# A change to a kernel

A Trainium2 kernel in raw Bass. Each change is traced through the code before it is run; then its result is given, and at the end why.

## The inputs

From the reference program:

~~~python
D_MODEL = 4096
BATCH = 1
SEQ = 256
DEPTH = 1
D_MIX = D_MODEL
MLSTM_WIDTH = D_MIX // 2
MLSTM_HEADS = 4
MLSTM_V_DIM = MLSTM_WIDTH // MLSTM_HEADS
MLSTM_QK_DIM = MLSTM_V_DIM // 2
MLSTM_QK_WIDTH = MLSTM_HEADS * MLSTM_QK_DIM
MLSTM_CHUNK = 64
CONV_WIDTH = 4
NSA_WIDTH = D_MIX - MLSTM_WIDTH
NSA_HEAD_DIM = 128
NSA_HEADS = NSA_WIDTH // NSA_HEAD_DIM
NSA_KV_GROUPS = 4
NSA_HPG = NSA_HEADS // NSA_KV_GROUPS
NSA_KV_WIDTH = NSA_KV_GROUPS * NSA_HEAD_DIM
CMP_BLOCK = 32
CMP_STRIDE = 16
SLC_BLOCK = 64
SLC_TOP_N = 16
WINDOW = 512
QUERY_BLOCK = 64
FORCE_BONUS = 1000.0
REL_BUCKETS = 32
REL_MAX_EXACT = REL_BUCKETS // 2
REL_MAX_DISTANCE = 1024
RMS_EPS = 1e-6
NEG_LOGIT = -1e30
SPLIT_SIZES = (
    MLSTM_QK_WIDTH, MLSTM_QK_WIDTH, MLSTM_WIDTH, MLSTM_WIDTH, MLSTM_WIDTH,
    MLSTM_HEADS, MLSTM_HEADS,
    NSA_WIDTH,
    NSA_KV_WIDTH, NSA_KV_WIDTH,
    NSA_KV_WIDTH, NSA_KV_WIDTH,
    NSA_KV_WIDTH, NSA_KV_WIDTH,
    3 * NSA_HEADS,
    NSA_WIDTH,
)
def setup_inputs(seed: int = 0) -> dict:
    key = jax.random.key(seed)
    ks = jax.random.split(key, 16)
    nrm = jax.random.normal
    f32 = jnp.float32
    return {
        "x": nrm(ks[0], (BATCH, SEQ, D_MODEL), f32),
        "norm_gain": 1.0 + 0.02 * nrm(ks[1], (D_MODEL,), f32),
        "w_in": nrm(ks[2], (D_MODEL, IN_COLS), f32) * D_MODEL ** -0.5,
        "w_conv": nrm(ks[3], (CONV_WIDTH, 2 * MLSTM_QK_WIDTH), f32) * CONV_WIDTH ** -0.5,
        "b_igate": 0.1 * nrm(ks[4], (MLSTM_HEADS,), f32),
        "b_fgate": 3.0 + 0.5 * nrm(ks[5], (MLSTM_HEADS,), f32),
        "mlstm_norm_gain": 1.0 + 0.02 * nrm(ks[6], (MLSTM_WIDTH,), f32),
        "cmp_k_pos": 0.1 * nrm(ks[7], (CMP_BLOCK, NSA_HEAD_DIM), f32),
        "cmp_k_w1": nrm(ks[8], (CMP_BLOCK, NSA_HEAD_DIM, NSA_HEAD_DIM), f32) * (CMP_BLOCK * NSA_HEAD_DIM) ** -0.5,
        "cmp_k_w2": nrm(ks[9], (NSA_HEAD_DIM, NSA_HEAD_DIM), f32) * NSA_HEAD_DIM ** -0.5,
        "cmp_v_pos": 0.1 * nrm(ks[10], (CMP_BLOCK, NSA_HEAD_DIM), f32),
        "cmp_v_w1": nrm(ks[11], (CMP_BLOCK, NSA_HEAD_DIM, NSA_HEAD_DIM), f32) * (CMP_BLOCK * NSA_HEAD_DIM) ** -0.5,
        "cmp_v_w2": nrm(ks[12], (NSA_HEAD_DIM, NSA_HEAD_DIM), f32) * NSA_HEAD_DIM ** -0.5,
        "rel_bias": 0.5 * nrm(ks[13], (REL_BUCKETS, NSA_HEADS), f32),
        "w_out": nrm(ks[14], (D_MIX, D_MODEL), f32) * D_MIX ** -0.5,
        "final_norm_gain": 1.0 + 0.02 * nrm(ks[15], (D_MODEL,), f32),
    }
def setup_inputs(seed=0):
    import zlib
    import numpy as np
    out = dict(_drawn_inputs(seed))
    spreads = {}
    factors = {'norm_gain': 3.787,
     'b_igate': 8.0,
     'mlstm_norm_gain': 7.184,
     'cmp_k_pos': 8.0,
     'cmp_k_w1': 2.716,
     'cmp_k_w2': 2.771,
     'cmp_v_pos': 5.289,
     'final_norm_gain': 2.826}
    for name, (base, spread) in spreads.items():
        noise = np.random.default_rng([zlib.crc32(name.encode()), seed]).standard_normal(out[name].shape)
        drawn = base * np.exp(spread * noise) if base else spread * noise
        out[name] = jnp.asarray(drawn.astype(out[name].dtype))
    for name, factor in factors.items():
        out[name] = (out[name] * factor).astype(out[name].dtype)
    return out
~~~

## The kernel

This version passes the check below. Parts that the changes do not touch are left out, as marked.

~~~python
import math
from contextlib import ExitStack
import numpy as np
import concourse.bass as bass
from concourse import mybir
F32 = mybir.dt.float32
F32R = mybir.dt.float32r
ALU = mybir.AluOpType
ACT = mybir.ActivationFunctionType
AX = mybir.AxisListType.X
P = 128
T = 256
TT = T // P
D = 4096
KT_IN = D // P
BW = 512
PAIRS = KT_IN // 2
RING = 4
LOADED = 32
LOOKAHEAD = 3
HEADS_M, QK_M, V_M = 4, 256, 512
GROUPS, HPG, DH = 4, 4, 128
HEADS_A = GROUPS * HPG
N_CMP, CMP_L, CMP_S = 15, 32, 16
BUCKETS = 32
EPS = 1e-6
NEG = -1e30
# ... lines 28 to 33 left out
N_IF, N_GATE = 2 * HEADS_M, 3 * HEADS_A
N_SMALL = N_IF + N_GATE
B_KV, B_Q0, B_NSA, B_MLSTM, B_OUT = 0, 6, 7, 15, 30
# ... lines 37 to 42 left out
def mixed_block():
    steps, extras = [], list(range(EXTRA))
    for c in range(PAIRS):
        if c % 2 == 1 or c >= 2 * SMALL_PAIRS:
            steps.append((extras.pop(0), None))
        steps.append((None, c))
# ... lines 49 to 65 stand in the diff
    def enter(self, i, per):
# ... lines 67 to 72 left out
        return v if self.i is None else self.i * self.per + v
# ... lines 74 to 80 stand in the diff
            return ctx.enter_context(nc.sbuf_tensor(name, [parts, cols], dt))
        def sem(name):
            return ctx.enter_context(nc.semaphore(name))
# ... lines 84 to 93 left out
        lhs_hi = sb("lhs_hi", KT_IN * T, F32R)[:, :].rearrange("p (k t) -> p k t", t=T)
# ... lines 95 to 104 left out
        lhs_lo = nc.alloc_sbuf_tensor_at("lhs_lo", [P, KT_IN * T], F32R, offset=lhs_lo_start)[
# ... lines 106 to 109 left out
        w_split = sb("w_split", 2 * RING * 2 * BW, F32R)[:, :].rearrange("p (s c) -> p s c", s=2)
        w_hi, w_lo = w_split[:, 0], w_split[:, 1]
# ... lines 112 to 124 stand in the diff
                for j, part in enumerate(("hi", "lo"))] for i, kind in enumerate("kv")]
# ... lines 126 to 129 left out
        Z = 32
        stage = at("stage", Z, TT * BW)[:, :].rearrange("p (a c) -> p a c", a=TT)
        ebuf = at("ebuf", Z + 4, TT * BW)[:, :].rearrange("p (a c) -> p a c", a=TT)
        gate_buf = at("gate_buf", Z + 8, TT * BW)[:, :].rearrange("p (a c) -> p a c", a=TT)
        toe = at("toe", Z + 12, HPG * T)
        v_split = at("v_split", Z + 16, 2 * 2 * TT * BW, F32R)[:, :].rearrange(
            "p (s j a c) -> p s j a c", s=2, j=2, a=TT)
        v_hi, v_lo = v_split[:, 0], v_split[:, 1]
# ... lines 138 to 149 stand in the diff
        conv_in = at("conv_in", Z + 16, 4 * PADT)[:, :].rearrange("p (c t) -> p c t", t=PADT)
# ... lines 151 to 168 left out
        hid_e = at("hid_e", Z + 40.5, 2 * 64)
# ... lines 170 to 180 stand in the diff
        w2, b_if = const["w2"], const["b_if"]
        bias_c = const["bias_c"].rearrange("p (a n h) -> p a n h", a=TT, h=HEADS_A)
# ... lines 183 to 201 left out
        acc = [[bank("acc_a0"), bank("acc_a1")], [bank("acc_b0"), bank("acc_b1")]]
# ... lines 203 to 208 stand in the diff
        half_in = sem("half_in")
# ... lines 210 to 212 left out
        consts_in = sem("consts_in")
# ... lines 214 to 223 left out
        pre_pe, pre_dve, pre_act, pre_pool = [sem(f"pre_{e}") for e in ("pe", "dve", "act", "pool")]
        ht_ready = sem("ht_ready")
        ht_hi = sem("ht_hi")
        ht_lo = sem("ht_lo")
# ... lines 228 to 233 left out
        s_ready = sem("s_ready")
# ... lines 235 to 238 left out
        pt_hi_done = sem("pt_hi_done")
        pt_lo_done = sem("pt_lo_done")
        o_ready = sem("o_ready")
        o_done = sem("o_done")
# ... lines 243 to 248 stand in the diff
        nm_done = sem("nm_done")
# ... lines 250 to 270 left out
        ym_done = sem("ym_done")
# ... lines 272 to 285 left out
        Y_COLS = D // 4
        LAST = (N_OUT - 1) * BW
        XC = 512
        T_CK, T_CV, T_SK, T_WK, T_AQ, T_MQK = 0, 1, 2, 3, 4, 8
# ... lines 290 to 295 left out
        def _(sp):
# ... lines 297 to 319 left out
            sp.dma_start(slot_of(0, 0, 1), w_all[0:P, 0:BW]).then_inc(half_in, 16)
# ... lines 321 to 331 left out
            fetch_xt(6)
# ... lines 333 to 338 stand in the diff
                fetch_x(i)
# ... lines 340 to 347 left out
            for t, done in enumerate((y0_done, y1_done)):
                for i in range(4):
                    cols = slice(i * Y_COLS, (i + 1) * Y_COLS)
                    sp.wait_ge(done, i + 1)
                    if (t, i) == (0, 3):
                        sp.wait_ge(y0_last, 1)
                    sp.dma_start(y_dram[:, t, cols], res[:, t, cols]).then_inc(stored, 16)
            sp.wait_ge(stored, 2 * 4 * 16)
        @block.tensor
        def _(pe):
            extra = 0
            def passes(dst, a, b, start, stop):
                pe.matmul(dst, a[0], b[0], start=start, stop=False)
                pe.matmul(dst, a[0], b[1], start=False, stop=False)
                return pe.matmul(dst, a[1], b[0], start=False, stop=stop)
            def two_products(dst, n, a, both, start, stop):
                pe.matmul(dst[:, 0:2 * n], a[0], both, start=start, stop=False)
                return pe.matmul(dst[:, 0:n], a[1], both[:, 0], start=False, stop=stop)
# ... lines 366 to 389 left out
            def transpose_stage(event, b):
                pe.wait_ge(acc0_free, b + 1)
                pe.wait_ge(acc1_free, b + 1)
                if not isinstance(event, int) or event > 0:
                    pe.wait_ge(tr_lo, event)
                for cc in range(4):
                    for t in range(TT):
                        o = (cc % 2) * T + t * P
                        last = pe.transpose((bv, bx)[cc // 2][:, o:o + P],
                                            stage[:, t, cc * P:(cc + 1) * P], ident)
                last.then_inc(tr_done, 1)
# ... lines 401 to 403 left out
            def early_pair(c):
# ... lines 405 to 427 left out
                pe.wait_ge(ht_hi, c)
# ... lines 429 to 431 left out
                pe.wait_ge(ht_lo, c + 1)
# ... lines 433 to 439 left out
                early_pair(c)
# ... lines 441 to 447 stand in the diff
                    for k in range(SMALL_K):
                        kk = i * SMALL_K + k
                        col = (q % RING) * 2 * BW + k * N_SMALL
# ... lines 451 to 455 left out
            def compressor_pair(q, j, i):
                for m in range(CMP_PL):
                    at_ = i * CMP_PL + m
                    cols = slice((q % RING) * 2 * BW, (q % RING + 1) * 2 * BW)
# ... lines 460 to 542 left out
            stream(5, 1, {1: [window_key_block]})
# ... lines 544 to 554 stand in the diff
                            for m in (k_hi, k_lo)]
                    passes(halves(bx)[:, :, 0:n], q, keys, True, True)
# ... lines 557 to 599 stand in the diff
                    last = pe.matmul((by, bz)[i // 4][:, (i % 4) * P:(i % 4 + 1) * P],
# ... lines 601 to 630 left out
            def head(h, blocks, last={}):
                pieces = head_pieces(h)
# ... lines 633 to 661 stand in the diff
                pair(B_OUT + 1, c, 1, ((acc0_free, B_OUT), (acc1_free, B_OUT)))
# ... lines 663 to 681 left out
        def _(act):
            chain = Count()
            extra = 0
            def link(ins):
                chain.n += 1
                ins.then_inc(act_chain, 1)
                act.wait_ge(act_chain, chain.value())
# ... lines 689 to 712 left out
            def transposed(event, dst):
                act.wait_ge(tr_done, event + 1)
                act.activation(dst(0), tiles(bv[:, :]), ACT.Copy)
                act.activation(dst(1), tiles(bx[:, :]), ACT.Copy).then_inc(tr_hi, 1)
            def staged_values(b, dst):
                act.wait_ge(acc1_free, b + 1)
                act.wait_ge(acc0_free, b + 1)
                act.activation(dst, stage[:, :, :], ACT.Copy).then_inc(v_split_hi, 1)
            act.wait_ge(warm_set, 1)
            act.activation(spare[:, 1:2], warm[:, 0:1].bitcast(F32), ACT.Copy)
            def first_hi(c):
# ... lines 724 to 726 left out
                for kk in (2 * c, 2 * c + 1):
                    last = act.activation(lhs_hi[:, kk, :], x_t[:, kk, :], ACT.Copy,
# ... lines 729 to 736 stand in the diff
                                          ACT.Copy, scale=gain_mix[:, kk:kk + 1])
                last.then_inc(ht_hi, 1)
            act.wait_ge(half_in, 16)
            act.activation(w_hi[:, 0:BW], w_raw[:, 0:BW], ACT.Copy).then_inc(half_hi, 1)
            act.wait_ge(w_loaded[0], LOADED)
            act.activation(w_hi[:, BW:2 * BW], w_raw[:, BW:2 * BW], ACT.Copy).then_inc(hi_done, 1)
# ... lines 743 to 746 left out
            for c in range(PAIRS):
# ... lines 748 to 750 left out
                if c >= PAIRS - 8:
                    i, t = divmod(c - (PAIRS - 8), 2)
                    act.wait_ge(x_in[2 * i], 16)
# ... lines 754 to 760 stand in the diff
            act.dma_start(toe[:, :], toe_bias[:, 0:HPG * T]).then_inc(toe_in, 16)
            def positions_hi():
                act.activation(cin[0][0][:, GROUPS * T:], pos_t[:, 0:CMP_L], ACT.Copy)
                act.activation(cin[1][0][:, GROUPS * T:], pos_t[:, CMP_L:2 * CMP_L], ACT.Copy
                               ).then_inc(pre_act, 1)
# ... lines 766 to 769 left out
            def small_exponentials():
                act.wait_ge(pre_dve, 4)
                act.activation(g_sig[:, :, :], small[:, :, N_IF:], ACT.Exp, scale=-1.0
                               ).then_inc(pre_act, 1)
                link(act.activation(log_f[:, :, :], f_abs[:, :, :], ACT.Exp, scale=-1.0))
                act.activation(log_f[:, :, :], log_f[:, :, :], ACT.Ln, bias=1.0
                               ).then_inc(pre_act, 1)
            def hidden_exponentials():
                act.wait_ge(pre_dve, 5)
                act.activation(hid_e[:, :], hid[:, :], ACT.Exp, scale=-1.0).then_inc(pre_act, 1)
# ... lines 780 to 786 stand in the diff
                               ).then_inc(pre_act, 1)
# ... lines 788 to 807 left out
            act.wait_ge(v_split_lo, 2)
# ... lines 809 to 815 stand in the diff
                        act.activation(halves(lg)[:, b, 0:n], halves(lg)[:, b, 0:n], ACT.Exp,
                                       bias=nmax[:, 1 + b:2 + b], accum_out=rsum[:, 1 + b:2 + b])
# ... lines 818 to 828 stand in the diff
                def gate_exp():
                    act.wait_ge(acc1_free, 2 * g + (B_NSA + 1))
                    act.wait_ge(acc0_free, 2 * g + (B_NSA + 1))
                    act.activation(ebuf[:, :, :], gate_buf[:, :, :], ACT.Exp, scale=-1.0
                                   ).then_inc(az_e, 1)
                def next_bias():
                    act.wait_ge(l_done, g * UNITS + UNITS)
                    act.dma_start(toe[:, :], toe_bias[:, bass.ds((g + 1) * HPG * T, HPG * T)]
                                  ).then_inc(toe_in, 16)
                entries = [(2, lambda: transposed(g + T_AQ, lambda i: q_hi[:, 2 * i:2 * i + 2, :])),
                           (16, take_gate), (17, gate_exp)]
                for u in range(UNITS):
# ... lines 841 to 846 stand in the diff
            def group(g, last=False):
                b, pieces = 2 * g + B_NSA, group_pieces(g, last)
                for n in range(2):
                    stream(b + n, {s - n * PAIRS: f for s, f in pieces.items()
                                   if n * PAIRS <= s < (n + 1) * PAIRS}, first=True)
                act.wait_ge(tr_done, g + (T_AQ + 1))
                take(b + 1, 0, stage[:, 0, :])
# ... lines 854 to 902 left out
            def head(h, blocks, last={}):
                b, pieces = 4 * h + B_MLSTM, head_pieces(h)
                pieces[3] = {1: [lambda: silu_gate(h)]}
                for c, late in last.items():
                    pieces[2].setdefault(c, []).extend(late)
                stage_free = ((tr_done, h + (T_MQK + 1)), (v_split_lo, h + 3), None,
                              (mz_done, h + 1))
                for n in range(blocks):
                    stream(b + n, pieces.get(n))
                    if stage_free[n] is not None:
                        act.wait_ge(*stage_free[n])
                    take(b + n, 1 - n % 2, stage[:, 0, :])
# ... lines 915 to 964 left out
        def _(dve):
            chain = Count()
            extra = 0
            def link(ins):
                chain.n += 1
                ins.then_inc(dve_chain, 1)
                dve.wait_ge(dve_chain, chain.value())
# ... lines 972 to 1006 left out
            def sigmoid(ready, buf, done, slots):
                flat_buf = flat(buf)
                def piece(i):
                    if i == 0:
                        dve.wait_ge(*ready)
                        link(dve.tensor_scalar(flat_buf, flat_buf, 1.0, None, ALU.add))
                    part = flat_buf[:, i * 256:(i + 1) * 256]
                    last = dve.reciprocal(part, part)
                    if i == 3:
                        last.then_inc(done, 1)
                return [(n, lambda i=i: piece(i)) for i, n in enumerate(slots)]
# ... lines 1018 to 1023 left out
            def first_lo(c):
                if c == 0:
                    dve.wait_ge(first_x_hi, 1)
                else:
                    dve.wait_ge(ht_hi, c)
                for kk in (2 * c, 2 * c + 1):
                    last = dve.scalar_tensor_tensor(
                        lhs_lo[:, kk, :], x_t[:, kk, :], gain_t[:, kk:kk + 1],
                        lhs_hi[:, kk, :].bitcast(F32), ALU.mult, ALU.subtract)
# ... lines 1033 to 1038 stand in the diff
                        lhs_lo[:, kk, :], (by, bz)[c % 2][:, k * T:(k + 1) * T],
                        gain_mix[:, kk:kk + 1], lhs_hi[:, kk, :].bitcast(F32), ALU.mult,
                        ALU.subtract)
                last.then_inc(ht_lo, 1)
# ... lines 1043 to 1049 left out
            dve.tensor_tensor(w_lo[:, 0:BW], w_raw[:, 0:BW], w_hi[:, 0:BW].bitcast(F32),
                              ALU.subtract).then_inc(half_lo, 1)
            dve.wait_ge(hi_done, 1)
            dve.tensor_tensor(w_lo[:, BW:2 * BW], w_raw[:, BW:2 * BW],
                              w_hi[:, BW:2 * BW].bitcast(F32), ALU.subtract).then_inc(lo_done, 1)
# ... lines 1055 to 1058 left out
            for c in range(PAIRS):
# ... lines 1060 to 1066 stand in the diff
            take(0, 0, stage[:, 1, :])
            def positions_lo():
                dve.wait_ge(pre_act, 2)
# ... lines 1070 to 1100 left out
            def hidden():
# ... lines 1102 to 1115 left out
                for j in range(2):
                    last = dve.tensor_scalar(hid[:, j * 64:(j + 1) * 64],
                                             hid[:, j * 64:(j + 1) * 64], hid_b[:, j:j + 1], None,
# ... lines 1119 to 1124 stand in the diff
                dve.scalar_tensor_tensor(log_f[:, :, :], small[:, :, HEADS_M:N_IF], 0.0,
# ... lines 1126 to 1129 left out
            def decay_columns():
                dve.wait_ge(pre_pe, 3)
                link(dve.tensor_copy(f_cum[:, :, :], bx[:, 0:8].rearrange("p (a h) -> p a h", a=TT)))
                dve.tensor_tensor(a_col[:, :, :], small[:, :, 0:HEADS_M], f_cum[:, :, :],
                                  ALU.subtract).then_inc(pre_dve, 1)
# ... lines 1135 to 1142 stand in the diff
                dve.tensor_tensor_scan(m_row[:, :], a_row[:, :], a_row[:, :], 0.0, ALU.max,
# ... lines 1144 to 1170 left out
            dve.wait_ge(v_split_lo, 2)
# ... lines 1172 to 1178 stand in the diff
                        dve.wait_ge(toe_in, g * 16 + 16)
                    dve.wait_ge(s_ready, g * UNITS + u + 1)
# ... lines 1181 to 1189 left out
                    link(dve.scalar_tensor_tensor(lg_c, by[:, NP16:NP16 + N_CMP], DH ** -0.5, lg_c,
                                                  ALU.mult, ALU.add))
# ... lines 1192 to 1205 stand in the diff
                    link(dve.reciprocal(coef[:, :], rsum[:, :]))
                    link(dve.tensor_tensor(coef[:, :], coef[:, :], flat(g_sig)[
                        :, bass.ds(3 * (g * HPG + hh) + t * N_GATE, 3)], ALU.mult))
                    for b in range(2):
                        dve.tensor_scalar(halves(lg)[:, b, 0:n], halves(lg)[:, b, 0:n],
                                          coef[:, 1 + b:2 + b], None, ALU.mult)
                    dve.scalar_tensor_tensor(lg[:, 512:512 + N_CMP], lg[:, 512:512 + N_CMP],
# ... lines 1213 to 1234 stand in the diff
            def group(g):
                b, pieces = 2 * g + B_NSA, group_pieces(g)
                for n in range(2):
                    stream(b + n, {s - n * PAIRS: f for s, f in pieces.items()
                                   if n * PAIRS <= s < (n + 1) * PAIRS}, first=True)
                dve.wait_ge(tr_done, g + (T_AQ + 1))
                take(b + 1, 0, stage[:, 1, :])
# ... lines 1242 to 1244 left out
            chain.leave(GROUPS - 1)
# ... lines 1246 to 1251 stand in the diff
                for i, bk in enumerate((by, bz)):
# ... lines 1253 to 1332 left out
            def head(h, blocks, last={}):
                b, pieces = 4 * h + B_MLSTM, head_pieces(h)
                for c, late in last.items():
                    pieces[2].setdefault(c, []).extend(late)
                pieces[3] = piece_map(*silu_gate(h), (8, lambda: head_output(h)))
                stage_free = ((tr_done, h + (T_MQK + 1)), (v_split_lo, h + 3), (mo_e, h + 1),
                              (mz_done, h + 1))
                for n in range(blocks):
                    stream(b + n, pieces.get(n))
                    dve.wait_ge(*stage_free[n])
                    take(b + n, 1 - n % 2, stage[:, 1, :])
# ... lines 1344 to 1398 left out
        def _(pool):
            chain = Count()
            def link(ins):
                chain.n += 1
                ins.then_inc(pool_chain, 1)
                pool.wait_ge(pool_chain, chain.value())
# ... lines 1405 to 1408 left out
            rsqrt_mean(rstd[:, :], ss[:, :], D, m_half[:, :]).then_inc(pre_pool, 1)
            pool.memset(gate_buf[:, 0, 0:1], 0.0).then_inc(az_free, 1)
# ... lines 1411 to 1413 left out
            def group(g):
# ... lines 1415 to 1424 stand in the diff
            def head(h):
                pool.wait_ge(conv_r, h + 1)
                pool.tensor_tensor(qk[:, :, :], qk[:, :, :], qk_sig, ALU.mult
                                   ).then_inc(qk_done, 1)
                pool.wait_ge(ssm_done, h + 1)
                link(pool.tensor_tensor(hr[:, :], ssm[:, :], eps_m[:, :], ALU.add))
                link(pool.tensor_tensor(hr[:, :], hr[:, :], inv_m[:, :], ALU.mult))
                pool.tensor_tensor(hr[:, :], hr[:, :], m_half[:, :], ALU.pow).then_inc(hr_done, 1)
                pool.wait_ge(mz_r, h + 1)
                pool.tensor_tensor(gate_buf[:, :, :], stage[:, :, :], ebuf[:, :, :], ALU.mult
                                   ).then_inc(mz_done, 1)
# ... lines 1436 to 1441 left out
            with pool.Fori(0, N_OUT - 1) as n:
                pool.wait_ge(sq_done, n + 1)
                for t in range(TT):
                    dst = res[:, t, bass.ds(n * BW, BW)]
                    last = pool.tensor_tensor(dst, dst, gain_f[:, bass.ds(n * BW, BW)], ALU.mult)
                last.then_inc(gained, 1)
            for t in range(TT):
# ... lines 1449 to 1455 stand in the diff
    exact = BUCKETS // 2
# ... lines 1457 to 1460 left out
def constants(mlstm_norm_gain, cmp_k_pos, cmp_v_pos, w_conv, cmp_k_w2, cmp_v_w2, b_igate, b_fgate,
              rel_bias):
    s, t = np.arange(P)[:, None], np.arange(P)[None, :]
    tri = (s <= t).astype(np.float32)
# ... lines 1465 to 1468 left out
    bias_c = np.where((dist >= 0)[:, :, None], rel_bias[buckets(dist)], np.float32(NEG))
    found = dict(
        ident=np.eye(P, dtype=np.float32), tri=tri,
        diag_mask=np.where(tri > 0, np.float32(0), np.float32(NEG)),
        cmp_01=by_token((dist >= 0).astype(np.float32)),
        gain_mix=np.concatenate([np.ones((P, KT_IN // 2), np.float32),
                                 mlstm_norm_gain.reshape(KT_IN // 2, P).T], axis=1),
        pos=np.concatenate([cmp_k_pos.T, cmp_v_pos.T], axis=1),
        conv=w_conv.reshape(4, 16, P).transpose(2, 1, 0).reshape(P, 64),
# ... lines 1478 to 1485 stand in the diff
    return toe.transpose(0, 2, 1).reshape(P, HEADS_A * T).astype(np.float32)
def weight_stream(w_in, w_out, cmp_k_w1, cmp_v_w1):
    def block(w, col, order=range(PAIRS)):
# ... lines 1489 to 1492 left out
    def extra(i):
        found = np.zeros((P, 2 * BW), w_in.dtype)
# ... lines 1495 to 1514 left out
        for col in (C_MV, C_MO, C_MZ):
# ... lines 1516 to 1519 left out
def kernel(x, norm_gain, w_in, w_conv, b_igate, b_fgate, mlstm_norm_gain,
# ... lines 1521 to 1524 left out
    (x, norm_gain, w_conv, b_igate, b_fgate, mlstm_norm_gain, cmp_k_pos, cmp_v_pos, cmp_k_w2,
# ... lines 1526 to 1538 stand in the diff
    for name, a in arrays.items():
        a = np.ascontiguousarray(a)
        feed[f"in_{name}"] = a
        args.append(nc.dram_tensor(f"in_{name}", a.shape, mybir.dt.from_np(a.dtype),
# ... lines 1543 to 1547 left out
~~~

## The check

Each version is built for the chip and then run in the instruction-level simulator with its race detector on. The run must end, and the outputs must be finite and agree with the reference within bounds. A version can fail by a data race, a semaphore race, a deadlock, NaN or inf, wrong values, a read of memory that it has not written, or a refusal by the build. The simulator fills memory that was never written with NaN and refuses most reads of bytes that still belong to an earlier tile. The race detector takes semaphore waits and drains, with what follows from them, as order. Queue order serves between TensorE's matmuls and transposes, except in the row-tile case below; on another engine it does not order a compute instruction's write after an earlier compute instruction's read, whatever the distance. It also counts as data races, when nothing orders them, two engines on one PSUM bank and 32-partition quadrant, reads included; two matmuls from different row tiles of one tiling mode into one bank and quadrant; and two Pool instructions in which different Q7 cores both read or both write the same 16 partitions, the cores being counted from each operand's start partition. A wait on an engine's compute instruction covers its earlier compute instructions. Most reads of SBUF or PSUM bytes last written under another tensor's name are refused, padding included.

## Change 1, to the kernel above

~~~diff
--- before.py
+++ after.py
@@ -49,17 +49,25 @@
     assert not extras
     return [(MIXED * PAIRS + j, *step) for j, step in enumerate(steps)]
 UNIT0, UNIT_STEP, UNITS = 3, 3, HPG * TT
+GATE_T = 30
 TOE = 383
 NP16 = 16
 CHUNKS = T // CMP_S
 CIN = GROUPS * T + CMP_L
 ROWS = CIN // CMP_S
 MIX_EARLY, MIX_LATE = PAIRS - 2, 11
+MIX_M = PAIRS // 2
 WARM = 8
 XT_CHUNKS = ((0, 2), (2, 4), (4, 6), (6, 8), (8, 12), (12, 16), (16, 24), (24, 32))
-CONST_COLS = (("ident", P), ("tri", P), ("diag_mask", P), ("cmp_01", TT * N_CMP),
-              ("gain_mix", KT_IN), ("pos", 2 * CMP_L), ("conv", 16 * 4), ("w2", 2 * P),
-              ("b_if", N_IF), ("bias_c", TT * N_CMP * HEADS_A))
+EARLY_COLS = (("tri", P), ("pos", 2 * CMP_L), ("w2", 2 * P), ("b_if", N_IF))
+CONST_COLS = (("ident", P), ("diag_mask", P), ("cmp_01", TT * N_CMP), ("gain_mix", KT_IN),
+              ("conv", 16 * 4), ("bias_c", TT * N_CMP * HEADS_A))
+UNIT_ORDER = [(hh, 1) for hh in range(HPG)] + [(hh, 0) for hh in range(HPG)]
+BATCHES = ((1, (0, 1), 1), (1, (2, 3), 3), (0, (0, 1, 2, 3), 7))
+STACK = 32
+STACKED = 2 * STACK + N_CMP
+def batch_of(u):
+    return next(j for j, (_, _, last) in enumerate(BATCHES) if u <= last)
 class Count:
     def __init__(self):
         self.base, self.n, self.i, self.per = 0, 0, None, 0
@@ -74,7 +82,7 @@
 def flat(ap):
     return ap.rearrange("p a b -> p (a b)")
 def hybrid_layer(nc, x, x_cols_first, w_all, final_norm_gain,
-                 consts, toe_bias, out):
+                 consts, early_consts, toe_bias, out):
     ctx = ExitStack()
     with ctx:
         def sb(name, cols, dt=F32, parts=P):
@@ -112,13 +120,13 @@
         w_raw = sb("w_raw", RING * 2 * BW)
         KIB = 1024
         arena_start = (nc.sbuf_base + 31) // 32 * 32
-        sb("arena", (32 * KIB + 55552) // 4)
+        sb("arena", (32 + 56) * KIB // 4 + KIB // 16)
         def at(name, kib, cols, dt=F32, parts=P):
             return nc.alloc_sbuf_tensor_at(name, [parts, cols], dt,
                                            offset=arena_start + int(kib * KIB))
         wide = at("wide", 0, TT * D)
         x_nat = wide[:, :].rearrange("p (a d) -> p a d", a=TT)
-        mix_a = wide[:, 0:D].rearrange("p (a c) -> p a c", a=TT)
+        mix_t = wide[:, 0:D].rearrange("p (k t) -> p k t", t=T)
         mix_m = wide[:, D:2 * D].rearrange("p (a c) -> p a c", a=TT)
         res = x_nat
         cin = [[at(f"cmp_{kind}_{part}", (2 * i + j) * 5.5, CIN, F32R)[:, :]
@@ -138,12 +146,9 @@
         q_hi, q_lo = [at(n, Z + 32 + 4 * i, HPG * T, F32R)[:, :].rearrange(
             "p (h t) -> p h t", t=T) for i, n in enumerate(("q_hi", "q_lo"))]
         lgs = [at(f"lg{i}", Z + 40 + 2.0625 * i, 512 + NP16) for i in range(2)]
-        pt_hi, pt_lo = [at(n, Z + 44.25 + 2 * i, 512, F32R) for i, n in enumerate(("pt_hi", "pt_lo"))]
-        pct_hi, pct_lo = [at(n, Z + 48.25 + 0.5 * i, P, F32R)
-                          for i, n in enumerate(("pct_hi", "pct_lo"))]
-        vc_split = at("vc_split", Z + 49.25, 2 * GROUPS * P, F32R)[:, :].rearrange(
-            "p (s c) -> p s c", s=2)
-        vc_hi, vc_lo = vc_split[:, 0], vc_split[:, 1]
+        vc = at("vc", Z + 44.25, GROUPS * P, F32R)
+        pct = at("pct", Z + 46.25, HPG * P, F32R)
+        pt_hi, pt_lo = [at(n, Z + 48.25 + 4 * i, 1024, F32R) for i, n in enumerate(("pt_hi", "pt_lo"))]
         hm = at("hm", Z + 12, TT * BW)[:, :].rearrange("p (a c) -> p a c", a=TT)
         m_wide = at("m_wide", Z + 12, 8 * P)[:, :].rearrange("p (i m) -> p i m", m=P)
         PADT = T + 3
@@ -170,11 +175,13 @@
         a_row = at("a_row", Z + 41, T, parts=4)
         m_row = at("m_row", Z + 42, T, parts=4)
         c128 = sb("c128", consts.shape[1])
+        c_early = at("c_early", Z + 16, early_consts.shape[1])
         const = {}
-        o = 0
-        for name, n in CONST_COLS:
-            const[name] = c128[:, o:o + n]
-            o += n
+        for tile, columns in ((c128, CONST_COLS), (c_early, EARLY_COLS)):
+            o = 0
+            for name, n in columns:
+                const[name] = tile[:, o:o + n]
+                o += n
         ident, tri, diag_mask = const["ident"], const["tri"], const["diag_mask"]
         cmp_01 = const["cmp_01"].rearrange("p (a n) -> p a n", a=TT)
         gain_mix, pos_t, conv_w = const["gain_mix"], const["pos"], const["conv"]
@@ -203,6 +210,15 @@
         bx, by, bz, bv = bank("bank_x"), bank("bank_y"), bank("bank_z"), bank("bank_v")
         def halves(t):
             return t[:, 0:512].rearrange("p (b s) -> p b s", b=2)
+        def transposed_tiles(u):
+            _, t = UNIT_ORDER[u]
+            if t:
+                return bz[:, :].rearrange("p (q c) -> p q c", c=P)
+            return halves(bz)[:, :, 0:P]
+        def in_batch(m, u):
+            hh, _ = UNIT_ORDER[u]
+            heads = BATCHES[batch_of(u)][1]
+            return m[:, :].rearrange("p (q h c) -> p q h c", h=len(heads), c=P)[:, :, hh - heads[0], :]
         x_in = [sem(f"x_in{i}") for i in range(8)]
         xt_in = [sem(f"xt_in{i}") for i in range(len(XT_CHUNKS))]
         first_x_hi = sem("first_x_hi")
@@ -243,6 +259,8 @@
         az_e = sem("az_e")
         az_r = sem("az_r")
         az_mul = sem("az_mul")
+        gt_ready = sem("gt_ready")
+        gt_done = sem("gt_done")
         az_free = sem("az_free")
         m_spread = sem("m_spread")
         nm_ready = sem("nm_ready")
@@ -333,6 +351,7 @@
             fetch_first(5, 6)
             fetch_xt(7)
             fetch_first(7)
+            sp.dma_start(c_early[:, :], early_consts).then_inc(consts_in, 16)
             sp.dma_start(c128[:, :], consts).then_inc(consts_in, 16)
             for i in range(8):
                 fetch_first(8 + i)
@@ -441,7 +460,7 @@
             for c in range(LOOKAHEAD, PAIRS):
                 pe.wait_ge(ht_lo, c + 1)
                 pair(0, c, 0)
-            pe.wait_ge(consts_in, 16)
+            pe.wait_ge(consts_in, 32)
             stream(1, 1, {6: [lambda: transpose_stage(T_CK, 0)]})
             def small_pair(q, i):
                 for t in range(TT):
@@ -544,11 +563,13 @@
             stream(B_Q0, 0)
             def group_pieces(g):
                 def logits(u):
-                    hh, t = divmod(u, TT)
+                    hh, t = UNIT_ORDER[u]
                     n = P * (t + 1)
                     q = [m[:, hh, t * P:(t + 1) * P] for m in (q_hi, q_lo)]
                     if u == 0:
                         pe.wait_ge(tr_lo, g + (T_AQ + 1))
+                        if g:
+                            pe.wait_ge(gt_done, g)
                     else:
                         pe.wait_ge(l_done, g * UNITS + u)
                     keys = [m.rearrange("p j g t -> p j (g t)")[:, :, bass.ds(g * T, n)]
@@ -557,43 +578,58 @@
                     two_products(by[:, :], NP16, q, kc_split[:, :, bass.ds(g * NP16, NP16)],
                                  True, True).then_inc(s_ready, 1)
                 def weights_t(u):
-                    t = u % TT
+                    _, t = UNIT_ORDER[u]
                     lg = lgs[u % 2]
                     pe.wait_ge(p_done, g * UNITS + u + 1)
+                    if u:
+                        pe.wait_ge(pt_lo_done, g * UNITS + u)
+                    if batch_of(u):
+                        pe.wait_ge(o_done, g * len(BATCHES) + batch_of(u))
                     for b in range(2):
                         for s in range(t + 1):
                             pe.transpose(bz[:, (2 * b + s) * P:(2 * b + s + 1) * P],
                                          halves(lg)[:, b, s * P:(s + 1) * P], ident)
-                    if u:
-                        pe.wait_ge(o_done, g * UNITS + u)
-                    pe.transpose(bv[0:N_CMP, 2 * P:3 * P], lg[:, 512:512 + N_CMP],
+                    pe.transpose(bv[0:N_CMP, 0:P], lg[:, 512:512 + N_CMP],
                                  ident).then_inc(pt_ready, 1)
-                def values(u):
-                    t = u % TT
-                    pe.wait_ge(pt_lo_done, g * UNITS + u + 1)
-                    for b in range(2):
-                        for s in range(t + 1):
-                            cols = slice((2 * b + s) * P, (2 * b + s + 1) * P)
-                            two_products(bv[:, :], P, (pt_hi[:, cols], pt_lo[:, cols]),
-                                         v_split[:, :, b, s, bass.ds(g * P, P)],
-                                         b == 0 and s == 0, False)
-                    two_products(bv[:, :], P, (pct_hi[0:N_CMP, :], pct_lo[0:N_CMP, :]),
-                                 vc_split[0:N_CMP, :, bass.ds(g * P, P)],
-                                 False, True).then_inc(o_ready, 1)
-                entries = [(1, lambda: transpose_stage(g + T_AQ, 2 * g + B_Q0))]
+                def values(j):
+                    t, heads, last_unit = BATCHES[j]
+                    n = len(heads) * P
+                    pe.wait_ge(pt_lo_done, g * UNITS + last_unit + 1)
+                    tiles = [(b, s) for b in range(2) for s in range(t + 1)]
+                    for i, (b, s) in enumerate(tiles):
+                        passes(bv[:, 0:n], [m[:, b, s, bass.ds(g * P, P)] for m in (v_hi, v_lo)],
+                               [m[:, i * n:(i + 1) * n] for m in (pt_hi, pt_lo)], i == 0, False)
+                    pe.matmul(bv[:, 0:n], vc[0:STACKED, bass.ds(g * P, P)],
+                              pct[0:STACKED, heads[0] * P:heads[0] * P + n], start=False,
+                              stop=True).then_inc(o_ready, 1)
+                def gate_t():
+                    pe.wait_ge(az_mul, g + 1)
+                    pe.wait_ge(pt_lo_done, g * UNITS + UNITS)
+                    for hh in range(HPG):
+                        for t in range(TT):
+                            o = (hh % 2) * T + t * P
+                            last = pe.transpose((bz, by)[hh // 2][:, o:o + P],
+                                                gate_buf[:, t, hh * P:(hh + 1) * P], ident)
+                    last.then_inc(gt_ready, 1)
+                def queries():
+                    if g:
+                        pe.wait_ge(o_done, g * len(BATCHES))
+                    transpose_stage(g + T_AQ, 2 * g + B_Q0)
+                entries = [(1, queries)]
                 for u in range(UNITS):
-                    s = UNIT0 + UNIT_STEP * u
-                    entries += [(s + 3, lambda u=u: weights_t(u)), (s + 4, lambda u=u: values(u))]
+                    entries.append((UNIT0 + UNIT_STEP * u + 3, lambda u=u: weights_t(u)))
+                for j, (_, _, u) in enumerate(BATCHES):
+                    entries.append((UNIT0 + UNIT_STEP * u + 4, lambda j=j: values(j)))
                 entries += [(UNIT0 + UNIT_STEP * u, lambda u=u: logits(u)) for u in range(UNITS)]
+                entries.append((GATE_T, gate_t))
                 return piece_map(*entries)
             def group(g):
                 b, pieces = 2 * g + B_NSA, group_pieces(g)
                 for n in range(2):
                     stream(b + n, 1 - n, {s - n * PAIRS: f for s, f in pieces.items()
                                           if n * PAIRS <= s < (n + 1) * PAIRS})
-            with pe.Fori(0, GROUPS - 1) as g:
+            for g in range(GROUPS):
                 group(g)
-            group(GROUPS - 1)
             def spread_m():
                 pe.wait_ge(m_spread, 1)
                 for i in range(HEADS_M * TT):
@@ -633,29 +669,25 @@
                 pieces[2] = last
                 for n in range(blocks):
                     stream(4 * h + B_MLSTM + n, 1 - n % 2, pieces.get(n))
-            def mix_t(c):
-                if c == 0:
+            def mix_columns(c):
+                if c == MIX_M:
                     pe.wait_ge(hm_done, HEADS_M)
-                if c < PAIRS // 2:
-                    src, col = mix_a, c * 2 * P
-                    pe.wait_ge(az_free, GROUPS + 1)
                 else:
-                    src, col = mix_m, (c - PAIRS // 2) * 2 * P
-                    pe.wait_ge(ym_done, (c - PAIRS // 2) // 2 + 1)
-                if c >= 2:
                     pe.wait_ge(ht_lo, PAIRS + c - 1)
+                col = (c - MIX_M) * 2 * P
+                pe.wait_ge(ym_done, (c - MIX_M) // 2 + 1)
                 for k in range(2):
                     for t in range(TT):
                         last = pe.transpose((by, bz)[c % 2][:, k * T + t * P:k * T + (t + 1) * P],
-                                            src[:, t, col + k * P:col + (k + 1) * P], ident)
+                                            mix_m[:, t, col + k * P:col + (k + 1) * P], ident)
                 last.then_inc(ht_ready, 1)
             spread_m()
             with pe.Fori(0, HEADS_M - 1) as h:
                 head(h, 4)
-            head(HEADS_M - 1, 3, {c + 2: [lambda c=c: mix_t(c)] for c in range(MIX_EARLY)})
+            head(HEADS_M - 1, 3, {c + 2: [lambda c=c: mix_columns(c)] for c in range(MIX_M, MIX_EARLY)})
             for c in range(PAIRS):
                 if MIX_LATE <= c < MIX_LATE + PAIRS - MIX_EARLY:
-                    mix_t(MIX_EARLY + c - MIX_LATE)
+                    mix_columns(MIX_EARLY + c - MIX_LATE)
                 pe.wait_ge(ht_lo, PAIRS + c + 1)
                 pair(B_OUT, c, 0, ((acc0_free, B_OUT - 1), (acc1_free, B_OUT - 1)))
             for c in range(PAIRS):
@@ -729,8 +761,13 @@
                                           scale=gain_t[:, kk:kk + 1])
                 last.then_inc(ht_hi, 1)
             def mix_hi(c):
-                act.wait_ge(ht_ready, c + 1)
                 act.wait_ge(pe_used, (B_OUT - 1) * PAIRS + (EXTRA + 1) + c)
+                if c < MIX_M:
+                    act.wait_ge(az_free, GROUPS + 1)
+                    act.activation(lhs_hi[:, 2 * c:2 * c + 2, :], mix_t[:, 2 * c:2 * c + 2, :],
+                                   ACT.Copy).then_inc(ht_hi, 1)
+                    return
+                act.wait_ge(ht_ready, c - MIX_M + 1)
                 for k in range(2):
                     kk = 2 * c + k
                     last = act.activation(lhs_hi[:, kk, :], (by, bz)[c % 2][:, k * T:(k + 1) * T],
@@ -754,7 +791,7 @@
                     act.wait_ge(x_in[2 * i + 1], 16)
                     link(act.activation(junk[:, :], x_nat[:, t, i * 1024:(i + 1) * 1024],
                                         ACT.Square, accum_out=ss8[:, t, i:i + 1]))
-            act.wait_ge(consts_in, 16)
+            act.wait_ge(consts_in, 32)
             act.activation(spare[:, 2:3], gain_t[:, 0:1], ACT.Copy).then_inc(pre_act, 1)
             act.wait_ge(pre_pool, 1)
             take(0, 0, stage[:, 0, :])
@@ -780,7 +817,8 @@
             def compressed_hi():
                 act.wait_ge(pre_pe, 2)
                 act.activation(kc_hi[:, :], by[:, 0:GROUPS * NP16], ACT.Copy)
-                act.activation(vc_hi[0:N_CMP, :], bz[0:N_CMP, :], ACT.Copy).then_inc(pre_act, 1)
+                act.activation(vc[STACK:STACK + N_CMP, :], bz[0:N_CMP, :], ACT.Copy)
+                act.activation(vc[0:N_CMP, :], bz[0:N_CMP, :], ACT.Copy).then_inc(pre_act, 1)
             def e_neg_m_exp():
                 act.wait_ge(pre_dve, 10)
                 act.activation(e_neg_m[:, :, :], e_neg_m[:, :, :], ACT.Exp, scale=-1.0
@@ -809,7 +847,7 @@
             take(B_Q0, 0, stage[:, 0, :])
             def group_pieces(g, last):
                 def exponentials(u):
-                    n = P * (u % TT + 1)
+                    n = P * (UNIT_ORDER[u][1] + 1)
                     lg = lgs[u % 2]
                     act.wait_ge(l_done, g * UNITS + u + 1)
                     for b in range(2):
@@ -818,11 +856,29 @@
                     act.activation(lg[:, 512:512 + N_CMP], lg[:, 512:512 + N_CMP], ACT.Exp,
                                    bias=nmax[:, 0:1], accum_out=rsum[:, 0:1]).then_inc(e_done, 1)
                 def weights_hi(u):
-                    n = P * (u % TT + 1)
+                    hh, _ = UNIT_ORDER[u]
+                    j = batch_of(u)
                     act.wait_ge(pt_ready, g * UNITS + u + 1)
-                    act.activation(halves(pt_hi)[:, :, 0:n], halves(bz)[:, :, 0:n], ACT.Copy)
-                    act.activation(pct_hi[0:N_CMP, :], bv[0:N_CMP, 2 * P:3 * P],
-                                   ACT.Copy).then_inc(pt_hi_done, 1)
+                    if j:
+                        act.wait_ge(o_ready, g * len(BATCHES) + j)
+                    act.activation(in_batch(pt_hi, u), transposed_tiles(u), ACT.Copy)
+                    for o in (2 * STACK, 0):
+                        last = act.activation(pct[o:o + N_CMP, hh * P:(hh + 1) * P],
+                                              bv[0:N_CMP, 0:P], ACT.Copy)
+                    last.then_inc(pt_hi_done, 1)
+                def outputs(j):
+                    t, heads, _ = BATCHES[j]
+                    n = len(heads)
+                    act.wait_ge(o_ready, g * len(BATCHES) + j + 1)
+                    act.activation(mix_t[:, bass.ds(g * HPG + heads[0], n), t * P:(t + 1) * P],
+                                   bv[:, 0:n * P].rearrange("p (h t) -> p h t", t=P),
+                                   ACT.Copy).then_inc(o_done, 1)
+                def gate_columns():
+                    act.wait_ge(gt_ready, g + 1)
+                    by_tile = ebuf[:, :, :].rearrange("p a c -> p (a c)")
+                    for i, bk in enumerate((bz, by)):
+                        last = act.activation(by_tile[:, i * 512:(i + 1) * 512], bk[:, :], ACT.Copy)
+                    last.then_inc(gt_done, 1)
                 def take_gate():
                     act.wait_ge(az_free, g + 1)
                     take(2 * g + B_NSA, 1, gate_buf[:, 0, :])
@@ -841,6 +897,9 @@
                     s = UNIT0 + UNIT_STEP * u
                     entries += [(s + 1, lambda u=u: exponentials(u)),
                                 (s + 3, lambda u=u: weights_hi(u))]
+                for j, (_, _, u) in enumerate(BATCHES):
+                    entries.append((UNIT0 + UNIT_STEP * u + 5, lambda j=j: outputs(j)))
+                entries.append((GATE_T + 1, gate_columns))
                 if not last:
                     entries.append((28, next_bias))
                 return piece_map(*entries)
@@ -1033,6 +1092,12 @@
                 last.then_inc(ht_lo, 1)
             def mix_lo(c):
                 dve.wait_ge(ht_hi, PAIRS + c)
+                if c < MIX_M:
+                    pair = slice(2 * c, 2 * c + 2)
+                    dve.tensor_tensor(lhs_lo[:, pair, :], mix_t[:, pair, :],
+                                      lhs_hi[:, pair, :].bitcast(F32), ALU.subtract
+                                      ).then_inc(ht_lo, 1)
+                    return
                 for k in range(2):
                     kk = 2 * c + k
                     last = dve.scalar_tensor_tensor(
@@ -1060,7 +1125,7 @@
                 if c + 3 < PAIRS:
                     first_lo(c + 3)
                 slot(0, c)
-            dve.wait_ge(consts_in, 16)
+            dve.wait_ge(consts_in, 32)
             dve.wait_ge(pre_act, 1)
             dve.tensor_reduce(ss[:, :], ss8[:, :, :], AX, ALU.add).then_inc(pre_dve, 1)
             dve.wait_ge(pre_pool, 1)
@@ -1119,6 +1184,8 @@
                                              ALU.add)
                 last.then_inc(pre_dve, 1)
             def sigmoids():
+                for m in (vc, pct):
+                    link(dve.memset(m[0:STACKED, :].bitcast(F32), 0.0))
                 dve.wait_ge(pre_act, 5)
                 link(dve.tensor_scalar(hid_e[:, :], hid_e[:, :], 1.0, None, ALU.add))
                 dve.reciprocal(hid_e[:, :], hid_e[:, :]).then_inc(pre_dve, 1)
@@ -1135,8 +1202,8 @@
                 dve.wait_ge(pre_act, 6)
                 dve.tensor_tensor(kc_lo[:, :], by[:, 0:GROUPS * NP16], kc_hi[:, :].bitcast(F32),
                                   ALU.subtract)
-                link(dve.tensor_tensor(vc_lo[0:N_CMP, :], bz[0:N_CMP, :],
-                                       vc_hi[0:N_CMP, :].bitcast(F32), ALU.subtract))
+                link(dve.tensor_tensor(vc[2 * STACK:STACKED, :], bz[0:N_CMP, :],
+                                       vc[0:N_CMP, :].bitcast(F32), ALU.subtract))
             def running_maximum():
                 dve.wait_ge(pre_pe, 4)
                 link(dve.tensor_copy(a_row[:, :], bx[0:4, 128:128 + T]))
@@ -1172,7 +1239,7 @@
             take(B_Q0, 0, stage[:, 1, :])
             def group_pieces(g):
                 def logits(u):
-                    hh, t = divmod(u, TT)
+                    hh, t = UNIT_ORDER[u]
                     n = P * (t + 1)
                     lg = lgs[u % 2]
                     if u == 0:
@@ -1192,14 +1259,8 @@
                     dve.tensor_reduce(nmax[:, 1:3], halves(lg)[:, :, 0:n], AX, ALU.max, negate=True)
                     dve.tensor_reduce(nmax[:, 0:1], lg[:, 512:512 + N_CMP], AX, ALU.max,
                                       negate=True).then_inc(l_done, 1)
-                def outputs(u):
-                    hh, t = divmod(u, TT)
-                    dve.wait_ge(o_ready, g * UNITS + u + 1)
-                    out_ = mix_a[:, t, bass.ds(g * BW + hh * P, P)]
-                    link(dve.tensor_copy(out_, bv[:, 0:P]))
-                    dve.tensor_tensor(out_, out_, bv[:, P:2 * P], ALU.add).then_inc(o_done, 1)
                 def weights(u):
-                    hh, t = divmod(u, TT)
+                    hh, t = UNIT_ORDER[u]
                     n = P * (t + 1)
                     lg = lgs[u % 2]
                     dve.wait_ge(e_done, g * UNITS + u + 1)
@@ -1213,22 +1274,23 @@
                                              coef[:, 0:1], cmp_01[:, t, :], ALU.mult, ALU.mult
                                              ).then_inc(p_done, 1)
                 def weights_lo(u):
-                    n = P * (u % TT + 1)
+                    hh, _ = UNIT_ORDER[u]
+                    cols = slice(hh * P, (hh + 1) * P)
                     dve.wait_ge(pt_hi_done, g * UNITS + u + 1)
-                    dve.tensor_tensor(halves(pt_lo)[:, :, 0:n], halves(bz)[:, :, 0:n],
-                                      halves(pt_hi)[:, :, 0:n].bitcast(F32), ALU.subtract)
-                    dve.tensor_tensor(pct_lo[0:N_CMP, :], bv[0:N_CMP, 2 * P:3 * P],
-                                      pct_hi[0:N_CMP, :].bitcast(F32), ALU.subtract
+                    dve.tensor_tensor(in_batch(pt_lo, u), transposed_tiles(u),
+                                      in_batch(pt_hi, u).bitcast(F32), ALU.subtract)
+                    dve.tensor_tensor(pct[STACK:STACK + N_CMP, cols], bv[0:N_CMP, 0:P],
+                                      pct[0:N_CMP, cols].bitcast(F32), ALU.subtract
                                       ).then_inc(pt_lo_done, 1)
                 def take_gate():
                     dve.wait_ge(az_free, g + 1)
                     take(2 * g + B_NSA, 1, gate_buf[:, 1, :])
                 entries = [(2, lambda: transposed(g + T_AQ, *two((q_hi, q_lo), lambda m: m))),
                            (16, take_gate)]
-                gate = sigmoid((az_e, g + 1), ebuf, az_r, (19, 22, 25, 28))
+                gate = sigmoid((az_e, g + 1), ebuf, az_r, (18, 20, 22, 24))
                 for u in range(UNITS):
                     s = UNIT0 + UNIT_STEP * u
-                    entries += [(s + 5, lambda u=u: outputs(u)), (s + 2, lambda u=u: weights(u)),
+                    entries += [(s + 2, lambda u=u: weights(u)),
                                 (s + 3, lambda u=u: weights_lo(u))]
                 entries += [(UNIT0 + UNIT_STEP * u, lambda u=u: logits(u)) for u in range(UNITS)]
                 return piece_map(*entries, *gate)
@@ -1246,6 +1308,7 @@
             group(GROUPS - 1)
             dve.tensor_copy(m_wide, flat(m_neg).unsqueeze(2)
                             .broadcast_to([P, HEADS_M * TT, P])).then_inc(m_spread, 1)
+            dve.wait_ge(o_ready, GROUPS * len(BATCHES))
             link(dve.memset(conv_in[:, :, 0:3], 0.0))
             def stabilisers():
                 dve.wait_ge(nm_ready, 1)
@@ -1415,10 +1478,11 @@
                 pool.wait_ge(az_r, g + 1)
                 pool.tensor_tensor(gate_buf[:, :, :], gate_buf[:, :, :], ebuf[:, :, :], ALU.mult
                                    ).then_inc(az_mul, 1)
-                pool.wait_ge(az_mul, g + 1)
-                pool.wait_ge(o_done, g * UNITS + UNITS)
-                dst = mix_a[:, :, bass.ds(g * BW, BW)]
-                pool.tensor_tensor(dst, dst, gate_buf[:, :, :], ALU.mult).then_inc(az_free, 1)
+                pool.wait_ge(gt_done, g + 1)
+                pool.wait_ge(o_done, (g + 1) * len(BATCHES))
+                dst = mix_t[:, bass.ds(g * HPG, HPG), :]
+                pool.tensor_tensor(dst, dst, ebuf[:, :, :].rearrange("p a c -> p (a c)").rearrange(
+                    "p (h t) -> p h t", t=T), ALU.mult).then_inc(az_free, 1)
             with pool.Fori(0, GROUPS - 1) as g:
                 group(g)
             group(GROUPS - 1)
@@ -1449,7 +1513,7 @@
                 pool.wait_ge(ssf_sum, t + 1)
                 rsqrt_mean(fr[:, t:t + 1], ss[:, t:t + 1], D, m_half[:, t:t + 1]
                            ).then_inc(fr_done, 1)
-GROUP_LINKS = 5 * UNITS + 1
+GROUP_LINKS = 4 * UNITS + 1
 HEAD_LINKS = 1 + 3 + 1 + 4 + 1 + 1
 def buckets(dist):
     n = np.maximum(dist, 0)
@@ -1478,8 +1542,9 @@
         w2=np.concatenate([cmp_k_w2, cmp_v_w2], axis=1),
         b_if=np.broadcast_to(np.concatenate([b_igate, b_fgate]), (P, N_IF)),
         bias_c=by_token(bias_c))
-    assert all(found[name].shape == (P, n) for name, n in CONST_COLS)
-    return np.concatenate([found[name] for name, _ in CONST_COLS], axis=1).astype(np.float32)
+    assert all(found[name].shape == (P, n) for name, n in CONST_COLS + EARLY_COLS)
+    return [np.concatenate([found[name] for name, _ in columns], axis=1).astype(np.float32)
+            for columns in (CONST_COLS, EARLY_COLS)]
 def key_bias(rel_bias):
     dist = T - P + np.arange(P)[:, None] - np.arange(T)[None, :]
     toe = np.where((dist >= 0)[:, :, None], rel_bias[buckets(dist)], np.float32(NEG))
@@ -1526,13 +1591,14 @@
      cmp_v_w2, rel_bias) = map(np.asarray, (
          x, norm_gain, w_conv, b_igate, b_fgate, mlstm_norm_gain, cmp_k_pos, cmp_v_pos, cmp_k_w2,
          cmp_v_w2, rel_bias))
+    kept, early = constants(mlstm_norm_gain, cmp_k_pos, cmp_v_pos, w_conv, cmp_k_w2, cmp_v_w2,
+                            b_igate, b_fgate, rel_bias)
     arrays = dict(
         x=x, x_cols_first=np.concatenate(
             [norm_gain.reshape(KT_IN, P).T,
              x[0].T.reshape(KT_IN, P, T).transpose(1, 0, 2).reshape(P, KT_IN * T)], axis=1),
         w_all=weight_stream(*map(np.asarray, (w_in, w_out, cmp_k_w1, cmp_v_w1))), final_norm_gain=final_norm_gain,
-        consts=constants(mlstm_norm_gain, cmp_k_pos, cmp_v_pos, w_conv, cmp_k_w2, cmp_v_w2,
-                         b_igate, b_fgate, rel_bias),
+        consts=kept, early_consts=early,
         toe_bias=key_bias(rel_bias))
     nc = bacc.Bacc("TRN2", target_bir_lowering=False, num_devices=1)
     feed, args = {}, []
~~~

### Trace

1. Hunks in order.
- Constants: `GATE_T=30`, `MIX_M=8`, `UNIT_ORDER` (t=1 heads first), three `BATCHES`, `STACK=32`, `STACKED=79`; constants split into `c128` and `c_early` (Z+16).
- Layout: arena resized; `mix_a` becomes `mix_t`; `vc`, `pct`, wider `pt_hi/pt_lo`; semaphores `gt_ready`, `gt_done`.
- SP: second DMA on `consts_in`; waits become 32.
- PE: `logits`, `weights_t`, batched `values`, `gate_t` (bz, by), `queries`; group loop unrolled; `mix_columns` from c=8.
- ACT: `mix_hi` direct branch, two `vc` copies, `weights_hi`, `outputs`, `gate_columns`.
- DVE: `mix_lo` branch, memsets of `vc`/`pct`, `vc` low part, `weights_lo`, `outputs` removed, sigmoid slots, `o_ready` wait.
- Pool: waits on `gt_done`, `o_done`; `GROUP_LINKS`; host arrays.

2. Space. The arena goes from 32768+55552 = 88320 B to (22528+64)·4 = 90368 B, up 2048. `c128` loses 128+64+256+8 = 456 columns, 1824 B. Net growth is 224 B. `pt_lo` starts at Z+52.25 and ends at Z+56.25 = 88.25 KiB = 90368 B, exactly the arena's end. `lg1` ends at Z+44.125, below `vc` at Z+44.25. The layout fits the arena.

3. Constants. `consts_in` at 32 needs both DMAs complete, and all three printed waits moved. `c_early` takes 1824 B at Z+16, inside `v_split`. Its readers (`tri`, `pos`, `w2`, `b_if`) must finish before the first `staged_values` write. The calls that place them are left out.

4. Link count. Old per unit: logits links, two in `weights`, one in `outputs`, 5 in all. With `outputs` gone that is 4·8, plus the sigmoid's one, which matches `4 * UNITS + 1`. The two memset links lie before the loop.

5. Step schedule in a group. logits(u) at 3+3u, `weights_t(u)` at 6+3u (6…27), `values` at 10, 16, 28, ACT `outputs` at 11, 17, 29, `gate_t` 30, `gate_columns` 31. Within step 6 PE runs `weights_t(0)` and then `logits(1)`.

6. Bank bv. `weights_t(1)` (step 9) writes `bv[0:15,0:P]` after `pt_lo_done >= 8g+1`, so both earlier readers are done. `values(0)` waits `pt_lo_done >= 8g+2`. `weights_t(2)` has `batch_of=1` and waits `o_done >= 3g+1`, given at ACT step 11. u=4 waits 3g+2, given at step 17. For g=1, u=0 has no wait. Does group 0's `outputs(2)` still read bv? `queries` at step 1 waits `o_done >= 3`, which closes it. `logits(0)` waits `tr_lo`, so the query transposes in bv are drained first.

7. Banks bz and by at `gate_t`. `pt_lo_done >= 8g+8` covers the last reads of bz. The last DVE read of by is logits(7), and `weights_t(7)` had waited `p_done >= 8g+8`, later on DVE. The next group's `logits(0)` waits `gt_done >= g`, and its `weights_t(0)` follows in PE order. After the last group, `spread_m` writes by and bz with `m_spread` as its only printed wait. DVE raises it after its final `take` calls, whose bodies are left out, so order against `gate_columns` (step 31) is not shown either way.

8. `pt` and `pct` reuse. Batch 0 uses `(q=4,h=2,c=128)`; column (2b+s)·256+h·128 matches `values` tile i·256. Batch 2 uses q=2, h=4, and `halves(bz)[:,:,0:P]` is [2,128], matching i·512. `weights_hi` waits `o_ready >= 3g+j`. For j=0 in g≥1, `outputs(2)` of the previous group already waited `o_ready >= 3g` on ACT. DVE inherits both through `pt_hi_done`.

9. Stacked product. `vc` rows 0, 32, 64 hold hi, hi, lo; `pct` rows hold hi, lo, hi. The sum is hi·hi + hi·lo + lo·hi. Rows 15–31 and 47–63 are zeroed by the memset. Start partitions 0, 32, 64 are quadrant starts, and each DVE subtract has one SBUF input and one PSUM input. `values` runs 128-row matmuls and then a 79-row one from partition 0, all at row position 0. The result is [d, head·token], which is the layout `mix_t[:, g*4+h, t*P:…]` expects.

10. The memset, `link(dve.memset(m[0:STACKED, :].bitcast(F32), 0.0))`, is at the top of `sigmoids`, before `wait_ge(pre_act, 5)`.
- `vc`/`pct` now span Z+44.25 to Z+48.25. Early tensors sit near there (`hid_e` Z+40.5, `a_row` Z+41, `m_row` Z+42 to Z+43). The definitions in lines 151–168 are left out, so an alias with `hid` or similar cannot be seen.
- ACT writes `vc[32:47]` in `compressed_hi` after `pre_pe >= 2`. Does that follow the memset? PE's compressed products need the hidden sigmoid, whose `pre_dve` increment comes after the memsets in `sigmoids`. The PE wait itself is unprinted, but the passing code needs it for the data.
- The zero rows of a float32r tile are written through an fp32 view. The Trainium skill does not say whether a float32r matmul may read such bytes. `warm[:, 0:1].bitcast(F32)` at ACT shows only a read through such a view.

11. `ebuf` in `gate_columns`. Pool reads it in the `az_mul` product, PE waits `az_mul`, and ACT waits `gt_ready`, so the write follows. Pool then reads it after `gt_done` and raises `az_free`. ACT's `take_gate` waits `az_free >= g+1` before `gate_exp` at step 17. The memset increment makes group g-1's value g+1. `gate_buf` is read by PE before `gt_ready`, which precedes `az_free`. `gate_t` layout: bz holds heads 0 and 1, by holds heads 2 and 3, each (hh%2)·256+t·128, matching `(h t)`.

12. Pool's removed `wait_ge(az_mul)` is replaced by `gt_done`, which follows from it. Is there a cycle? `az_r` comes at DVE step 24, `az_mul` next, `gate_t` at 30, `gt_done` at 31, `az_free` after that, needed at step 16 of the next group. `exponentials(u+1)` at 7+3u and `weights(u+1)` at 8+3u come before `weights_t(u+1)` at 9+3u. Every wait points to an earlier step.

13. Mix phase. `ht_hi` reaches 15 after the prologue as `first_lo` counts it, so `PAIRS+c` means `mix_hi(c)` is done. `mix_hi` for c<8 waits `az_free >= 5` and `pe_used`. `mix_columns(8)` writes by after `hm_done`; c=9 waits `ht_lo >= 24` (mix_lo 0–7), c=10 waits 25 (mix_lo(8) has read by). `ht_ready` counts from c=8, and `c-MIX_M+1` is 1 there. `gain_mix` is 1 for the first 16 tiles, so dropping the scale keeps values. That half is the attention half in both versions.

14. `conv_in` memset at Z+16 overwrites `v_split`, last read by `values(2)`. The new `o_ready >= 12` replaces the wait lost with DVE `outputs`. `m_wide` overlays `toe`, whose last reader is DVE logits(7), followed by links in `weights(7)`.

15. Weighing. No printed line gives a certain fault. The riskiest new access is the bv transpose of unit 0 against the previous group's `outputs(2)`, closed by `pe.wait_ge(o_done, g * len(BATCHES))`. Open points rest on unprinted lines: `spread_m` against the last `gate_columns`, early aliases under the memset, and the fp32-view zeroing. The forecast is a pass, with a PSUM race or a build refusal as the likeliest alternatives.

Verdict before the run: it passes the check (chance of passing: 57 in 100).

### Result

The version passed the check. It also gave the right result on a Trainium2 chip.

## Why change 1 passed

A near version failed with a data race:

~~~text
PsumBankConflict: PSUM bank conflict (core 0): Activation READ(bank_y) and the earlier PE WRITE(bank_y) both use PSUM bank 5, partitions 0-31, and nothing orders them: the earlier instruction is PE instruction #1719 and engine Activation is only synchronized with PE instructions through #1714.
Prior Instruction I-2341 :  PE Matmult out=[dt.float32@bank_y_set:[[512, 128], [1, 16]]] in=[dt.float32r@kc_split_set:[[128, 128], [1, 16]], dt.float32r@q_lo_64_set+384:[[1024, 128], [1, 128]]] start_tensor_calc=False stop_tensor_calc=True tile_size=(128, 128) tile_position=(0, 0)  update:S[s_ready]++1
[cut]
~~~

From that version to this one (the hunks that bear on the fault; one other is left out):

~~~diff
--- before.py
+++ after.py
@@ -584,9 +584,11 @@
                     if u:
                         pe.wait_ge(pt_lo_done, g * UNITS + u)
+                    if batch_of(u):
+                        pe.wait_ge(o_done, g * len(BATCHES) + batch_of(u))
                     for b in range(2):
                         for s in range(t + 1):
                             pe.transpose(bz[:, (2 * b + s) * P:(2 * b + s + 1) * P],
                                          halves(lg)[:, b, s * P:(s + 1) * P], ident)
-                    pe.transpose(by[0:N_CMP, P:2 * P], lg[:, 512:512 + N_CMP],
+                    pe.transpose(bv[0:N_CMP, 0:P], lg[:, 512:512 + N_CMP],
                                  ident).then_inc(pt_ready, 1)
                 def values(j):
@@ -612,5 +612,9 @@
                                                 gate_buf[:, t, hh * P:(hh + 1) * P], ident)
                     last.then_inc(gt_ready, 1)
-                entries = [(1, lambda: transpose_stage(g + T_AQ, 2 * g + B_Q0))]
+                def queries():
+                    if g:
+                        pe.wait_ge(o_done, g * len(BATCHES))
+                    transpose_stage(g + T_AQ, 2 * g + B_Q0)
+                entries = [(1, queries)]
                 for u in range(UNITS):
                     entries.append((UNIT0 + UNIT_STEP * u + 3, lambda u=u: weights_t(u)))
@@ -861,5 +865,5 @@
                     for o in (2 * STACK, 0):
                         last = act.activation(pct[o:o + N_CMP, hh * P:(hh + 1) * P],
-                                              by[0:N_CMP, P:2 * P], ACT.Copy)
+                                              bv[0:N_CMP, 0:P], ACT.Copy)
                     last.then_inc(pt_hi_done, 1)
                 def outputs(j):
@@ -1276,5 +1280,5 @@
                     dve.tensor_tensor(in_batch(pt_lo, u), transposed_tiles(u),
                                       in_batch(pt_hi, u).bitcast(F32), ALU.subtract)
-                    dve.tensor_tensor(pct[STACK:STACK + N_CMP, cols], by[0:N_CMP, P:2 * P],
+                    dve.tensor_tensor(pct[STACK:STACK + N_CMP, cols], bv[0:N_CMP, 0:P],
                                       pct[0:N_CMP, cols].bitcast(F32), ALU.subtract
                                       ).then_inc(pt_lo_done, 1)
~~~

The weak place is the PSUM bank that receives the transposed compressed weights. `weights_t(u)` and `logits(u+1)` share step 6+3u on PE. `logits(u+1)` waits only on `l_done` and writes `by` through `two_products(by[:, :], NP16, ...)`, while ACT reads the transpose after `pt_ready` and, from the second batch on, an `o_ready` raised earlier still; neither covers those matmuls.

The near version put that transpose in `by[0:N_CMP, P:2 * P]`. Its message names I-2341, the matmul that raises `s_ready`, with `q_lo` at offset 384 = 1·256 + 128, which is unit 1. ACT was ordered only through #1714. Three `passes` matmuls and two `two_products` matmuls lead to #1719, so the reader is likely `weights_hi(0)`. The columns were disjoint. The rule, from the message and from the Trainium skill, "PSUM — Partial Sum Buffer", is that two engines on one bank and 32-partition quadrant collide at any address. The near version on a chip: not run.

This version writes `bv[0:N_CMP, 0:P]`, a bank that `logits` does not write. The starting kernel also used `bv`, guarded by `o_done`. Here `pt_lo_done >= g * UNITS + u` clears the previous unit's readers for u above 0; for u = 0 the wait on `pt_lo_done` in the previous group's `gate_t` does. `pe.wait_ge(o_done, g * len(BATCHES) + batch_of(u))` clears ACT's `outputs` within a group, and `pe.wait_ge(o_done, g * len(BATCHES))` in `queries` clears it across groups.

The trace in hindsight. Step 6 decided it: it listed the users of `bv` and closed them with `pt_lo_done` and the two `o_done` waits. It did not note that `logits` leaves `bv` alone.

Step 12 is false in "Every wait points to an earlier step": `weights_hi(u)` waits `pt_ready` and `weights_lo(u)` waits `pt_hi_done`, both raised in the same step 6+3u. These run PE, ACT, DVE and form no cycle.

Steps 3, 4, 7, 10 and 14 rested partly on left-out lines, and step 10 argued from what the passing code needs. The pass settles `spread_m` against the last `gate_columns`, aliases under the memsets and the readers of `c_early`. The build accepted the fp32-view zeroing, and the chip result was right.

To carry over. When a change places a small PE result in a PSUM bank, list every matmul that PE may issue into that bank and quadrant after the semaphore its reader waits on, disjoint columns included. Each such write must be ordered against the reader, for example by a wait on the reader's completion, or go to a different bank or quadrant.
